# A change to a kernel

A Trainium2 kernel in raw Bass. Each change is traced through the code before it is run; then its result is given, and at the end why.

## The inputs

From the reference program:

~~~python
D_MODEL = 1024
BATCH = 1
SEQ = 512
DEPTH = 2
BLOCK = 128
A_HEADS = 8
A_HEAD_DIM = 64
A_WIDTH = A_HEADS * A_HEAD_DIM
DILATED = ((128, 1), (512, 4), (2048, 16))
B_WIDTH = D_MODEL - A_WIDTH
SCONV_WIDTH = 3
IN_SPLITS = (A_WIDTH, A_WIDTH, A_WIDTH, B_WIDTH, B_WIDTH, B_WIDTH)
IN_WIDTH = sum(IN_SPLITS)
RET_HEADS = 4
RET_KDIM = D_MODEL // RET_HEADS
RET_VDIM = 2 * D_MODEL // RET_HEADS
RET_CHUNK = 128
ROPE_BASE = 10000.0
D_FF = 2816
FFN_CONV_WIDTH = 3
EPS = 1e-6
N_EVEN = (DEPTH + 1) // 2
N_ODD = DEPTH // 2
HEAD_DIM = 64
NSA_HEADS = 8
NSA_KV_HEADS = 2
NSA_GROUP = NSA_HEADS // NSA_KV_HEADS
SB_HEADS = 8
CMP_BLOCK = 32
CMP_STRIDE = 16
SLC_BLOCK = 64
SLC_TOPK = 16
WINDOW = 512
WIN_QBLOCK = 128
SLC_QCHUNK = 64
SB_QBLOCK = 128
CONV_WIDTH = 3
ROPE_THETA = 10000.0
RMS_EPS = 1e-6
NEG_INF = -1e30
FORCE_BONUS = 1e4
NSA_WIDTH = NSA_HEADS * HEAD_DIM
KV_WIDTH = NSA_KV_HEADS * HEAD_DIM
SB_WIDTH = SB_HEADS * HEAD_DIM
IN_WIDTH_2 = sum(IN_SPLITS_2)
def setup_inputs(seed=0):
    out = dict(first_inputs(seed))
    for name, value in second_inputs(seed + 1).items():
        if name != "x":
            out[name + "_2"] = value
    return out
def setup_inputs(seed=0):
    import zlib
    import numpy as np
    out = dict(_drawn_inputs(seed))
    spreads = {}
    factors = {'even_q_gain': 8.0,
     'even_k_gain': 8.0,
     'ret_gn_gain': 5.057,
     'g_pre_mix_2': 2.805,
     'ck_pe_2': 8.0,
     'ck_b1_2': 26.536,
     'cv_pe_2': 8.0,
     'cv_b1_2': 35.29,
     'g_post_mix_2': 3.507,
     'g_pre_ffn_2': 3.097,
     'conv_b_2': 5.909,
     'g_post_ffn_2': 4.352}
    for name, (base, spread) in spreads.items():
        noise = np.random.default_rng([zlib.crc32(name.encode()), seed]).standard_normal(out[name].shape)
        drawn = base * np.exp(spread * noise) if base else spread * noise
        out[name] = jnp.asarray(drawn.astype(out[name].dtype))
    for name, factor in factors.items():
        out[name] = (out[name] * factor).astype(out[name].dtype)
    return out
~~~

## The kernel

This version passes the check below. Parts that the changes do not touch are left out, as marked.

~~~python
import math
from collections import namedtuple
from contextlib import ExitStack
import numpy as np
import concourse.bass as bass
from concourse import mybir
F32 = mybir.dt.float32
F32R = mybir.dt.float32r
I32 = mybir.dt.int32
ALU = mybir.AluOpType
ACT = mybir.ActivationFunctionType
AX = mybir.AxisListType
S = 512
NQ = 4
DT = 8
FT = 22
EPS = 1e-6
NEG = -1e30
RING = 4
# ... lines 20 to 32 left out
for _name, _n in (("ident", 128), ("ones", 128), ("tri", 128), ("neg", 128), ("rot", 128), ("blk", 2), ("mhalf", 64),
                  ("causal", 512), ("cadd", 124), ("c01", 124), ("invf", 1)):
    CST[_name] = _at
    _at += _n
# ... lines 37 to 42 stand in the diff
    def tell(self, *events, by=1):
        self.count += by
        for event in events:
            assert self.at.setdefault(event, self.count) == self.count, event
        return self.handle
class Queue:
    def __init__(self, engine):
        self.engine, self.seen = engine, {}
    def wait_ge(self, flag, event):
        if self.engine is None:
            return
        v = flag.at[event]
        if self.seen.get(id(flag), 0) < v:
            self.seen[id(flag)] = v
            self.engine.wait_ge(flag.handle, v)
# ... lines 58 to 85 left out
def weights(D):
# ... lines 87 to 94 left out
    def ffn(f):
        u = W.stationary(D[f"w_up{f}"], 0, [("up", f, "g")], 40)
        W.stationary(D[f"w_up{f}"], u, [("up", f, i) for i in range(5, 2 * FT)], DT)
        W.stationary(D[f"w_down{f}"], 0, [("down", f, j) for j in range(DT)], FT)
# ... lines 99 to 123 left out
class Kit:
# ... lines 125 to 135 left out
    def xh(self, j):
        return self.XH[:, j * S:(j + 1) * S]
    def xl(self, j):
        return self.XL[:, j * S:(j + 1) * S]
    def x(self, j):
        return self.X[:, j * S:(j + 1) * S]
    def tmp(self, i):
        return self.TMP[:, i * S:(i + 1) * S]
# ... lines 144 to 154 left out
    def cs(self, name, n=128):
        return self.C[:, CST[name]:CST[name] + n]
    def vec(self, name, i=0):
        return self.VC[:, VEC[name] + i:VEC[name] + i + 1]
    def up(self, i):
# ... lines 160 to 164 left out
    def bank(self, event):
        return self.BK[self.place.get(event, 0)]
def bc(ap, dims):
    return bass.AP(ap.tensor, ap.offset, [list(ap.ap[0])] + [list(d) for d in dims])
def memory(nc, ctx):
    K = Kit()
    def sb(name, n, dt=F32):
        return ctx.enter_context(nc.sbuf_tensor(name, [128, n], dt))
    K.X = sb("x", DT * S)
    at = nc.sbuf_base
    K.XH = sb("xh", DT * S, F32R)
    K.XM = nc.alloc_sbuf_tensor_at("xm", [128, DT * S], F32, offset=at)
    K.XL = sb("xl", DT * S, F32R)
    K.RB = sb("ring", RING * UNIT)
    K.WH = sb("wh", SPLIT * HALF, F32R)
    K.WL = sb("wl", SPLIT * HALF, F32R)
    at = nc.sbuf_base
    K.BIG = sb("big", 22528)
    K.BIGR = nc.alloc_sbuf_tensor_at("bigr", [128, 22528], F32R, offset=at)
    at = nc.sbuf_base
    K.PP = sb("pp", 10 * S)
    PPR = nc.alloc_sbuf_tensor_at("ppr", [128, 10 * S], F32R, offset=at)
    at = nc.sbuf_base
    K.TMP = sb("tmp", 5 * S)
    K.TMPR = nc.alloc_sbuf_tensor_at("tmpr", [128, 5 * S], F32R, offset=at)
    K.ROPE = sb("rope", 2 * S)
    K.RSB = sb("rs", S)
    K.C = sb("cst", NCST)
    K.SM = sb("sm", 256)
    K.VC = sb("vec", NVEC)
    K.BK = [ctx.enter_context(nc.psum_tensor(f"bank{i}", [128, 512], F32)) for i in range(8)]
    K.F = Flags(*[Flag(ctx.enter_context(nc.semaphore(f"s_{name}"))) for name in FLAGS])
    K.place = {}
    B, BR, PP = K.BIG, K.BIGR, K.PP
    K.Q = [K.big(j * S) for j in range(8)]
    K.VT = B[:, 4096:6144]
    K.BT = [K.big(6144 + j * S) for j in range(4)]
    K.DIL, K.RT = K.big(20640), K.bigr(21152)
    K.HL = PPR[:, 2048:2240]
    K.POSI = PP[:, 0:S].bitcast(I32)
    K.GA = [K.big(j * S) for j in range(16)]
    K.OA = [K.big(8192 + j * S) for j in range(16)]
    K.RQ = [K.big(16384 + j * S) for j in range(4)]
    K.RV = B[:, 18432:20480]
    K.WT = [K.big(20480 + j * S) for j in range(4)]
    K.cosr, K.sinr = PP[:, 2048:2560], PP[:, 2560:3072]
    K.NQT = [K.big(j * S) for j in range(4)]
    K.KSL, K.KWN, K.KC, K.VCB = K.big(2048), K.big(2560), K.big(3072, 544), K.big(3616, 544)
    K.kcr, K.vcr = (t.rearrange("p (n r) -> p n r", r=16) for t in (K.KC, K.VCB))
    K.TM = K.big(4160, 1120)
    K.tmq = K.TM.rearrange("p (q n) -> p q n", q=NQ)
    K.SBQ = [K.big(5280 + j * S) for j in range(4)]
    K.SBK = [K.big(7328 + j * S) for j in range(4)]
    K.SBV, K.CS = K.big(9376, 2048), K.big(19616, 1024)
    K.GM = [K.big(11424 + j * S) for j in range(16)]
    K.ropes = [K.KC[:, 16:528], *K.NQT, K.KSL, K.KWN]
    K.hid, K.gates = K.big(20640, 128), K.big(20896, 96)
    K.gv = K.gates.rearrange("p (q n) -> p q n", q=NQ)
    K.kcc, K.vcc = K.big(20992, 64), B[0:64, 21056:21184]
    off = {3: 0, 2: 128, 1: 384, 0: 768}
    K.SPB = [K.big(2048 + off[0]), K.big(3328 + off[0]), K.big(20640 + off[0]), K.CS[:, 0:512]]
    K.SPH = [{kt: K.bigr(o + off[kt], S - 128 * kt) for kt in (1, 2, 3)} for o in (2048, 3328, 20640)]
    K.SPH.append({1: K.bigr(20128, 384), 2: K.bigr(4608, 256), 3: K.bigr(20512, 128)})
    K.SPL = [{kt: K.TMPR[:, o + off[kt]:o + off[kt] + S - 128 * kt] for kt in (1, 2, 3)} for o in (0, 768, 1536)]
    K.SPL.append({1: K.bigr(21920, 384), 2: K.TMPR[:, 2304:2560], 3: K.bigr(22304, 128)})
    K.TN = K.bigr(4864, 256)
# ... lines 231 to 247 left out
        for m, parts in enumerate((((3, 1, 0),), ((3, 2, 0),), ((2, 1, 0), (0, 1, 384)), ((2, 2, 0), (0, 2, 384)),
                                   ((1, 1, 0), (1, 2, 256)))):
# ... lines 250 to 268 left out
GAIN = {("e",): ("even_norm", 0), ("f", 0): ("ffn_norm", 0), ("r",): ("odd_norm", 0), ("f", 1): ("ffn_norm", 8),
# ... lines 270 to 281 left out
def build(nc, D, out):
    with ExitStack() as ctx:
        K = memory(nc, ctx)
        K.D, K.out, K.W = D, out, weights(D)
# ... lines 286 to 291 left out
        def _(e):
            sync_program(e, Queue(e), K)
        @block.scalar
        def _(e):
            scalar_program(e, Queue(e), K)
        @block.vector
        def _(e):
            vector_program(e, Queue(e), K)
        @block.gpsimd
        def _(e):
            gpsimd_program(e, Queue(e), K)
        @block.tensor
        def _(e):
            tensor_program(e, Queue(e), K)
def sync_program(e, q, K):
    F, W = K.F, K.W
    e.dma_start(K.x(0), K.D["x"][:, 0:S]).then_inc(F.x0.tell("x", by=16), 16)
    for u, (src, width, pieces) in enumerate(W.units):
        if u >= RING:
            before = W.units[u - RING][2]
# ... lines 312 to 334 left out
def tensor_program(e, q, K):
    F, W, BK = K.F, K.W, K.BK
    vacated = {}
    at = [-1, 0]
    turn = [[5, 6, 7], 0]
    def empty(b):
        for flag, event in vacated.get(b, ()):
            q.wait_ge(flag, event)
    def next_bank():
        b = turn[0][turn[1] % len(turn[0])]
        turn[1] += 1
        return b
    def take():
        if at[1] == 0:
            at[0] += 1
        p, c = at[0], at[1]
        at[1] = (at[1] + 1) % 4
        return p, c
    def high(o, p, c, oh, start):
        if c == 0:
            q.wait_ge(F.hi, ("piece", p))
        e.matmul(o, K.wh(p, c * 128, 128), oh, start=start, stop=False, skip_group_check=True)
        if c == 0:
            q.wait_ge(F.lo, ("piece", p))
        e.matmul(o, K.wl(p, c * 128, 128), oh, start=False, stop=False, skip_group_check=True)
    def low(o, p, c, ol, stop, *events):
        m = e.matmul(o, K.wh(p, c * 128, 128), ol, start=False, stop=stop, skip_group_check=True)
        if c == 3:
            events += (("piece", p),)
        if events:
            m.then_inc(F.proj.tell(*events), 1)
    def xn(s):
        def oh(k):
            q.wait_ge(F.act, ("xh", s, k))
            return K.xh(k)
        def ol(k):
            q.wait_ge(F.dve, ("xl", s, k))
            return K.xl(k)
        return oh, ol
    def steps(key, nk, operand, freed, b=None, hooks={}):
        b = next_bank() if b is None else b
        K.place[key] = b
        for k in range(nk):
            oh = operand[0](k)
            if k == 0:
                empty(b)
            p, c = take()
            high(BK[b][:, :], p, c, oh, k == 0)
            low(BK[b][:, :], p, c, operand[1](k), k == nk - 1, *([("tile", *key)] if k == nk - 1 else []))
            if k in hooks:
                hooks[k]()
            if k < nk - 1:
                yield
        vacated[b] = [(freed, ("freed", *key))]
        yield
# ... lines 390 to 398 stand in the diff
                    K.place[(*key, m)] = b
                    vacated[b] = [(F.dve, ("freed", *key, m))]
                parts.append(take())
                high(BK[b][:, :], *parts[m], oh, k == 0)
            ol = operand[1](k)
            for m, b in enumerate(banks):
                low(BK[b][:, :], *parts[m], ol, k == nk - 1, *([("tile", *key, m)] if k == nk - 1 else []))
            if k in hooks:
                hooks[k]()
    def by_token(key, n, s, flag, hooks={}):
        for k in range(DT):
# ... lines 410 to 412 left out
            q.wait_ge(F.act, ("xh", s, k))
            q.wait_ge(F.dve, ("xl", s, k))
            for i in range(NQ):
# ... lines 416 to 425 left out
                events = [("tile", *key, i)] if k == DT - 1 else []
                if i == NQ - 1:
                    events.append(("piece", p))
                if events:
                    m.then_inc(F.proj.tell(*events), 1)
            if k in hooks:
                hooks[k]()
    def sums(s, slot, b=2, apart=None):
        q.wait_ge(F.pool if s in POOLED else F.dve, ("sq", s))
        q.wait_ge(F.cst, "cst")
        empty(b)
        vacated[b] = [(F.dve, ("ms", s))]
        for i in range(NQ):
            m = e.matmul(BK[b][:, i:i + 1], K.tmp(slot)[:, i * 128:(i + 1) * 128], K.cs("ones", 1), start=i == 0,
                         stop=apart is None and i == NQ - 1, skip_group_check=True)
        if apart is not None:
            q.wait_ge(F.act, ("sq", s, DT - 1))
            for i in range(NQ):
                m = e.matmul(BK[b][:, i:i + 1], K.tmp(apart)[:, i * 128:(i + 1) * 128], K.cs("ones", 1), start=False,
                             stop=i == NQ - 1, skip_group_check=True)
        m.then_inc(F.stat.tell(("sums", s)), 1)
    def spread(s, at, b, freed, event):
        q.wait_ge(F.pool, ("rsn", s))
        empty(b)
        vacated[b] = [(freed, event)]
        for i in range(NQ):
            m = e.matmul(BK[b][:, i * 128:(i + 1) * 128], bc(K.SM[:, at + i:at + i + 1], [[0, 128]]), K.cs("ident"),
                         start=True, stop=True, skip_group_check=True)
        m.then_inc(F.stat.tell(("spread", s)), 1)
    def norm(s, first=1, second=3):
        return {first: lambda: sums(s, (DT - 1) % 3), second: lambda: spread(s, 224, 3, F.act, ("rs", s))}
    def square_sums(j):
        q.wait_ge(F.act, ("qksq", j))
        for i in range(NQ):
            m = e.matmul(BK[4][:, 16 * i + 2 * j:16 * i + 2 * j + 2], K.tmp(j % 5)[:, i * 128:(i + 1) * 128],
                         K.cs("blk", 2), start=j == 0 and i == 0, stop=j == 7, skip_group_check=True)
        m.then_inc(F.stat.tell(("qksq", j)), 1)
    def fills(gens):
        gens = list(gens)
        def fill(n):
            while n > 0 and gens:
                try:
                    next(gens[0])
                    n -= 1
# ... lines 470 to 476 stand in the diff
            if t < n:
                if steps[t].early is not None:
                    cmp_turn(L[1], steps[t].early)
                for pair in steps[t].pairs:
                    for i, u in enumerate(pair):
# ... lines 482 to 486 left out
                        m = e.matmul(BK[i][:, u.at:u.at + w], u.q[r, u.qt * 128:w], u.k[r, 0:w], start=True, stop=True,
                                     skip_group_check=True)
# ... lines 489 to 493 left out
            if 0 <= t - 2 < n:
                for i in range(2):
                    q.wait_ge(F.dve, ("p", L, t - 2, i))
                    empty(2 + i)
                    for pair in steps[t - 2].pairs:
                        u = pair[i]
                        for c in range(u.at, u.at + (u.qt + 1) * 128, 128):
                            m = e.transpose(BK[2 + i][:, c:c + 128], K.pr(2 * (t - 2) + i)[:, c:c + 128], K.cs("ident"))
                    m.then_inc(F.attn.tell(("turned", L, t - 2, i)), 1)
                    vacated[2 + i] = [(F.act, ("pt", L, t - 2, i))]
# ... lines 504 to 510 stand in the diff
                    e.matmul(BK[4][:, :], K.vcc, K.cp(step.cmp)[0:64, :], start=True, stop=False,
                             skip_group_check=True).then_inc(F.attn.tell(("cmpv", L[1], step.cmp)), 1)
                q.wait_ge(F.act, step.pairs[0][0].vready)
                for pair in step.pairs:
                    for kt in range(pair[0].qt + 1):
                        for i, u in enumerate(pair):
                            q.wait_ge(F.act, ("pt", L, t - 3, i))
                            c = u.at + kt * 128
                            m = e.matmul(BK[4][u.base:u.base + 64, u.qt * 128:(u.qt + 1) * 128], u.v(kt),
                                         K.pt(2 * (t - 3) + i)[:, c:c + 128], start=u.start and kt == 0,
# ... lines 521 to 527 stand in the diff
        q.wait_ge(F.dve, ("cmp", l))
        empty(b)
        for i in range(NQ):
            c0 = (4 * j + i) * 64
            m = e.transpose(BK[b][0:64, i * 128:(i + 1) * 128], K.CS[:, c0:c0 + 64], K.cs("ident"))
        m.then_inc(F.attn.tell(("ct", l, j)), 1)
        vacated[b] = [(F.act, ("ct", l, j))]
# ... lines 535 to 548 left out
    m.then_inc(F.attn.tell("qkrow"), 1)
    fill = fills(steps(("ec", i), DT, xn(s), F.dve) for i in range(12))
    fill(8)
    q.wait_ge(F.act, "qkrow")
    for n, j in enumerate((0, 4, 1, 5, 2, 6, 3, 7)):
        b = n % 4
        empty(b)
        p, c = take()
# ... lines 557 to 559 left out
        m = e.matmul(BK[b][:, :], K.wh(p, c * 128, 128), K.RT, start=True, stop=True)
        if c == 3:
            m.then_inc(F.proj.tell(("piece", p), ("sel", j)), 1)
# ... lines 563 to 572 stand in the diff
    def mixed_low(k):
        q.wait_ge(F.dve, ("ol", "e", k))
        return K.bigr(12288 + k * S)
# ... lines 576 to 578 left out
    def hidden(f):
        def oh(k):
            q.wait_ge(F.act, ("hh", f, k))
            return K.bigr(k * S)
        def ol(k):
            q.wait_ge(F.dve, ("hl", f, k))
            return K.bigr((FT + k) * S)
        return oh, ol
# ... lines 587 to 600 stand in the diff
        for part in range(2):
            tile(("rqk", h, 2 * which + part), DT, xn(s), F.dve)
    def ret_stats(h):
        sums(("rh", h), 4, b=4)
    def ret_spread(h):
        spread(("rh", h), 64, 4, F.dve, ("of", h, 3))
    last = [turn[0][(turn[1] - 1 - i) % 6] for i in range(6)]
    group(("r", "g"), DT, xn(s), sorted((4, 5, 6, 7), key=lambda b: -last.index(b)), norm(s))
    turn[0] = [5, 6, 7]
    by_token(("rv", 0), 512, s, F.act)
    for h in range(4):
        for kt in range(NQ):
            w = S - kt * 128
            empty(kt)
            for part in range(2):
                for which in range(2):
                    q.wait_ge(F.pool, ("rot", h, which, part))
                m = e.matmul(BK[kt][:, 0:w], K.RQ[2 + part][:, kt * 128:(kt + 1) * 128], K.RQ[part][:, kt * 128:S],
                             start=part == 0, stop=part == 1)
            m.then_inc(F.attn.tell(("rs", h, kt)), 1)
# ... lines 621 to 638 left out
    def gated(k):
        q.wait_ge(F.act, ("oh", k))
        return K.bigr(k * S)
    def gated_low(k):
        q.wait_ge(F.dve, ("ol", k))
# ... lines 644 to 649 left out
    ffn(1, False)
    for l in range(2):
        s = ("n", l)
        def rotated(r):
            b = 2 + (r + 1) % 2
            q.wait_ge(F.dve, ("ra", l, r))
            empty(b)
# ... lines 657 to 663 stand in the diff
        tile(("n", l, 6), DT, xn(s), F.dve)
        rotated(2)
        rotated(3)
        tile(("n", l, 7), DT, xn(s), F.dve)
        rotated(4)
        turn[0] = [5, 6, 7]
        for i in range(2):
# ... lines 671 to 673 left out
            else:
                q.wait_ge(F.dve, ("freed", "n", l, "g", 1))
            q.wait_ge(F.dve, ("pe", l))
            empty(i)
            for part in range(2):
                u = W.raws["w1", l, 2 * i + part]
                q.wait_ge(K.landed(u), ("unit", u))
                for n in range(16):
                    for kv in range(2):
                        r = slice(64 * kv, 64 * kv + 64)
                        m = e.matmul(BK[i][r, 32 * part:32 * part + 32], K.slot(u)[r, n * 64:(n + 1) * 64],
                                     c[r, 2 * part:2 * part + 32, n], start=part == 0 and n == 0, stop=n == 15,
                                     skip_group_check=True)
                m.then_inc(F.attn.tell(("cmp", l, i, part), ("unit", u)), 1)
# ... lines 688 to 691 left out
        def compressed():
            w2 = K.VC[:, VEC["w2"] + 128 * l:VEC["w2"] + 128 * l + 128]
            for kv in range(2):
# ... lines 695 to 698 left out
                e.matmul(BK[4][r, 0:31], w2[r, 0:64], K.hid[r, 64:95], start=True, stop=True,
                         skip_group_check=True).then_inc(F.attn.tell(("kc", l, kv)), 1)
                q.wait_ge(F.act, ("gel", l, 1))
                empty(5 + kv)
                e.matmul(BK[5 + kv][32 * kv:32 * kv + 31, 0:64], K.hid[r, 96:127], w2[r, 64:128], start=True, stop=True,
                         skip_group_check=True).then_inc(F.attn.tell(("vc", l, kv)), 1)
# ... lines 705 to 707 left out
        q.wait_ge(F.act, ("kcc", l))
        for g in range(4):
# ... lines 710 to 713 left out
            for i in range(NQ):
                c0 = (g % 2 * 4 + i) * 64
                m = e.matmul(BK[b][:, c0:c0 + 64], K.NQT[g][:, i * 128:(i + 1) * 128], K.kcc, start=True, stop=True,
                             skip_group_check=True)
            if g % 2:
                m.then_inc(F.attn.tell(("cmps", l, b)), 1)
                vacated[b] = [(F.dve, ("cs", l, b))]
        for j in range(8):
# ... lines 722 to 728 stand in the diff
            r, b = slice(64 * kv, 64 * kv + 64), n % 4
            q.wait_ge(F.dve, ("freed", "sb", l, 4 + j))
            empty(b)
            e.matmul(BK[b][:, 0:S - kt * 128], K.SBK[j][r, kt * 128:(kt + 1) * 128], K.SBQ[j][r, kt * 128:S], start=True,
                     stop=True, skip_group_check=True).then_inc(F.attn.tell(("z", l, n)), 1)
        def sb_acc(n):
# ... lines 735 to 745 left out
            for k2 in range(kt + 1, 4):
                w2 = S - k2 * 128
                e.matmul(BK[b][:, w - w2:w], K.TN[:, 128:256], K.SPH[m][k2], start=False, stop=False, skip_group_check=True)
                i = e.matmul(BK[b][:, w - w2:w], K.TN[:, 128:256], K.SPL[m][k2], start=False, stop=True,
                             skip_group_check=True)
            i.then_inc(F.attn.tell(("acc", l, n)), 1)
            vacated[b] = [(F.act, ("w", l, n))]
        def sb_pv(n):
            j, kt, kv = n // 8, 3 - n % 8 // 2, n % 2
            h, base = 2 * j + kv, 64 * kv
# ... lines 756 to 767 stand in the diff
                sb_z(2 * t + 1)
            fill(2)
            if 0 <= t - 1 < 16:
                sb_acc(2 * t - 2)
                sb_acc(2 * t - 1)
            fill(2)
            if 0 <= t - 2 < 16:
# ... lines 775 to 781 stand in the diff
        def merged_low(k):
            q.wait_ge(F.dve, ("yl", l, k))
            return K.bigr((8 + k) * S)
        both = xn(("y", l))
# ... lines 786 to 793 left out
def scalar_program(e, q, K):
    F, W, BK = K.F, K.W, K.BK
    nxt = [0]
    def hi_to(p):
        while nxt[0] <= min(p, len(W.pieces) - 1):
# ... lines 799 to 807 left out
            e.activation(K.wh(i, 0, w), K.raw(i), ACT.Copy, bias=0.0, scale=1.0).then_inc(F.hi.tell(("piece", i)), 1)
    def hi_for(key):
        hi_to(W.ahead(key))
    def prescale(s, j):
        e.activation(K.xh(j), K.x(j), ACT.Copy, bias=0.0, scale=K.vec(GAIN[s][0], GAIN[s][1] + j)).then_inc(
            F.act.tell(("xh", s, j)), 1)
    def square(s, j, src):
        e.activation(K.tmp(j % 3), src, ACT.Square, bias=0.0, scale=1.0).then_inc(F.act.tell(("sq", s, j)), 1)
    def rs_row(s):
        q.wait_ge(F.stat, ("spread", s))
        e.activation(K.RSB[:, :], BK[3][:, :], ACT.Copy, bias=0.0, scale=1.0).then_inc(F.act.tell(("rs", s)), 1)
    def group(key, n, feed, hooks={}, nk=DT, ahead=3):
        for k in range(ahead):
            feed(k)
        for k in range(nk):
            if ahead == 3:
                hi_to(W.first[key] + ((k + 1) * n - 1) // 4 + 3)
            if k + ahead < DT:
                feed(k + ahead)
            hi_to(W.first[key] + ((k + 1) * n - 1) // 4 + 3)
            if k in hooks:
                hooks[k]()
    def nothing(j):
# ... lines 831 to 836 left out
    def by_token(key, n, dst, s, accum=None, hooks={}):
# ... lines 838 to 910 left out
    def qk_high():
        q.wait_ge(F.pool, "qkrs")
        q.wait_ge(F.dve, "qkzero")
        e.activation(bc(K.HL, [[48, 4], [1, 16]]), bc(K.SM[:, 64:128], [[16, 4], [1, 16]]), ACT.Copy, bias=0.0,
                     scale=1.0).then_inc(F.act.tell("qkhigh"), 1)
# ... lines 916 to 947 left out
    def ffn(f, late, feed):
# ... lines 949 to 998 left out
    def ret_square(h):
        for m in range(4):
            q.wait_ge(F.dve, ("oa", h, m))
            e.activation(K.tmp(1 + m), K.OA[4 * h + m], ACT.Square, bias=0.0, scale=1.0).then_inc(F.act.tell(("rsq", h, m)), 1)
    def ret_out(h, m):
        q.wait_ge(F.dve, ("og", h, m))
        e.activation(K.bigr((4 * h + m) * S), K.tmp(m), ACT.Copy, bias=0.0, scale=1.0).then_inc(
# ... lines 1006 to 1008 left out
    for h in range(4):
        for m in range(4):
            hi_for(("rg", h, m))
            q.wait_ge(F.dve, ("freed", "rg", h, m))
            e.activation(K.GA[4 * h + m], K.GA[4 * h + m], ACT.Silu, bias=0.0, scale=1.0).then_inc(
# ... lines 1014 to 1019 left out
    group(("ro", "g"), 3, nothing, {5 + m: lambda m=m: ret_out(3, m) for m in range(4)}, 16)
    residual(("ro",), ("f", 1))
    ffn(1, False, nothing)
    residual(("down", 1), ("n", 0))
    def post(s, key):
        for j in range(DT):
            hi_for((*key, j))
            q.wait_ge(F.proj, ("tile", *key, j))
# ... lines 1028 to 1044 stand in the diff
        for i in range(5, 8):
            hi_for(("n", l, i))
        for i in range(2):
            q.wait_ge(F.attn, ("cmp", l, i, 1))
            e.activation(K.hb(i), BK[i][:, 0:64], ACT.Copy, bias=0.0, scale=1.0).then_inc(F.act.tell(("hb", l, i)), 1)
# ... lines 1050 to 1052 left out
            e.activation(K.hid[:, 64 + 32 * i:95 + 32 * i], K.hid[:, 32 * i:32 * i + 31], ACT.Gelu_apprx_tanh,
                         bias=K.SM[:, 160 + i:161 + i], scale=1.0).then_inc(F.act.tell(("gel", l, i)), 1)
        def compressed():
            for kv in range(2):
# ... lines 1057 to 1059 left out
                e.activation(K.vcc[r, 64 * kv:64 * kv + 64], BK[5 + kv][r, 0:64], ACT.Copy, bias=0.0,
                             scale=1.0).then_inc(F.act.tell(("vcc", l, kv), *([("vcc", l)] if kv else [])), 1)
            q.wait_ge(F.dve, ("zero", l))
            e.activation(K.kcc[0:64, 0:31], BK[4][0:64, 0:31], ACT.Copy, bias=0.0, scale=1.0).then_inc(
                F.act.tell(("kc0", l)), 1)
            e.activation(K.kcc[64:128, 32:63], BK[4][64:128, 0:31], ACT.Copy, bias=0.0, scale=1.0).then_inc(
# ... lines 1066 to 1068 left out
        q.wait_ge(F.act, ("freed", "tm", l, 3))
        e.activation(K.gv, K.tmq[:, :, 256:280], ACT.Exp, bias=0.0, scale=-1.0).then_inc(F.act.tell(("gexp", l)), 1)
        q.wait_ge(F.dve, ("csub", l))
        c2d = bc(K.CS, [[32, 32], [1, 31]])
        e.activation(c2d, c2d, ACT.Exp, bias=0.0, scale=1.0).then_inc(F.act.tell(("cexp", l)), 1)
# ... lines 1074 to 1082 left out
        for t in range(18):
            pair = (2 * t, 2 * t + 1)
            kt = 3 - t % 4
            if t < 16:
                if t and (t - 1) % 4 < 3:
                    for n in (2 * t - 2, 2 * t - 1):
# ... lines 1089 to 1092 left out
                        e.activation(K.SPH[m % 4][kt1], K.pr(n)[:, 0:S - kt1 * 128], ACT.Copy, bias=0.0, scale=1.0).then_inc(
                            F.act.tell(("sph", l, n)), 1)
                for n in pair:
                    a = K.pr(n)[:, 0:S - kt * 128]
                    q.wait_ge(F.dve, ("zmin", l, n))
                    e.activation(a, a, ACT.Exp, bias=0.0, scale=1.0).then_inc(F.act.tell(("zexp", l, n)), 1)
                for n in pair:
                    a = K.pr(n)[:, 0:S - kt * 128]
                    q.wait_ge(F.act, ("zexp", l, n))
                    e.activation(a, a, ACT.Ln, bias=K.cs("ones", 1), scale=1.0).then_inc(F.act.tell(("zln", l, n)), 1)
            merge_to(fill_nsa(22) + 4 * (t + 1))
            if 0 <= t - 1 < 16:
                for n in (2 * t - 2, 2 * t - 1):
# ... lines 1106 to 1109 left out
                    e.activation(K.pt(n)[:, 0:w], BK[n % 4][:, 0:w], ACT.Exp, bias=0.0, scale=1.0).then_inc(
# ... lines 1111 to 1114 left out
            if 0 <= t - 2 < 16 and (t - 2) % 4 == 3:
                j = (t - 2) // 4
                q.wait_ge(F.attn, ("pv", l, 2 * t - 3))
                e.activation(K.SBQ[j], BK[4][:, :], ACT.Copy, bias=0.0, scale=1.0).then_inc(F.act.tell(("os", l, j)), 1)
        split(("y", l), [(K.SBQ[j], F.act, ("os", l, j)) for j in range(4)], 4)
        for m in range(DT):
            for i in range(2):
                q.wait_ge(F.dve, ("freed", "gm", l, m + 8 * i))
                e.activation(K.GM[m + 8 * i], K.GM[m + 8 * i], ACT.Sigmoid, bias=0.0, scale=1.0).then_inc(
                    F.act.tell(("sig", l, m + 8 * i)), 1)
            hi_for(("y", l, 2 * m + 1))
# ... lines 1126 to 1133 stand in the diff
    def lo_to(p):
        while nxt[0] <= min(p, len(W.pieces) - 1):
            i = nxt[0]
            nxt[0] += 1
# ... lines 1138 to 1143 left out
    def prescale(s, j):
        q.wait_ge(F.act, ("xh", s, j))
        e.scalar_tensor_tensor(out=K.xl(j), in0=K.x(j), scalar=K.vec(GAIN[s][0], GAIN[s][1] + j),
                               in1=K.xh(j).bitcast(F32), op0=ALU.mult, op1=ALU.subtract).then_inc(
            F.dve.tell(("xl", s, j)), 1)
    def add_squares(s, j, final):
        q.wait_ge(F.act, ("sq", s, j))
        if j > 1:
            q.wait_ge(F.dve, ("sqa", s, j - 1))
        e.tensor_tensor(K.tmp(j % 3), K.tmp(j % 3), K.tmp((j - 1) % 3), ALU.add).then_inc(
            F.dve.tell(("sqa", s, j), *([("sq", s)] if j == final else [])), 1)
    def mean_square(s, n, b=2, width=NQ):
        q.wait_ge(F.stat, ("sums", s))
        e.tensor_scalar(K.SM[:, 0:width], BK[b][:, 0:width], 1.0 / n, EPS, ALU.mult, ALU.add).then_inc(
            F.dve.tell(("ms", s)), 1)
    def group(key, n, feed, hooks={}, nk=DT, ahead=3):
        for k in range(ahead):
            feed(k)
        for k in range(nk):
            if k + ahead < DT:
                feed(k + ahead)
            lo_to(W.first[key] + ((k + 1) * n - 1) // 4 + 3)
            if k in hooks:
                hooks[k]()
    def nothing(j):
        pass
    def norm(s):
        return {1: lambda: mean_square(s, DT * 128)}
# ... lines 1172 to 1177 left out
        e.tensor_tensor(dst, K.bank(key)[:, :], K.RSB[:, :], ALU.mult).then_inc(F.dve.tell(("freed", *key), *events), 1)
    def by_token(key, hooks={}):
# ... lines 1180 to 1226 left out
        key = ("e", "g", j) if j < 3 else ("e", j)
# ... lines 1228 to 1275 left out
    def sconv(f):
        j, part = f // 3, f % 3
        c, t = K.tmp(2 * j % 4), K.tmp((2 * j + 1) % 4)
        w = [K.vec("sconv", 3 * j + n) for n in range(3)]
        key = ("ec", f)
# ... lines 1281 to 1287 left out
            e.tensor_tensor(c, c, K.bank(key)[:, :], ALU.mult).then_inc(F.dve.tell(("freed", *key)), 1)
# ... lines 1289 to 1301 left out
            e.tensor_tensor(K.BT[j], t, K.bank(key)[:, :], ALU.mult).then_inc(F.dve.tell(("freed", *key), ("bt", j)), 1)
    done = [0]
# ... lines 1304 to 1336 left out
    def ffn(f, late, feed):
# ... lines 1338 to 1402 left out
    def rotate(h, which):
        keys = [("r", "g", 2 * which + i) if h == 0 else ("rqk", h, 2 * which + i) for i in range(2)]
        for i in range(2):
            q.wait_ge(F.proj, ("tile", *keys[i]))
        if h or which:
            q.wait_ge(F.pool, ("rot", h if which else h - 1, 1 - which, 1))
        if h and which == 0:
# ... lines 1410 to 1420 stand in the diff
            e.tensor_scalar(K.SM[:, 148 + i:149 + i], K.SM[:, 144 + i:145 + i], -1.0 / 512, None, ALU.mult).then_inc(
                F.dve.tell(("mean", h, i)), 1)
            v = K.RV[:, i * S:(i + 1) * S]
            q.wait_ge(F.dve, ("mean", h, i))
            e.tensor_scalar(v, v, K.SM[:, 148 + i:149 + i], None, ALU.add).then_inc(F.dve.tell(("rvc", h, i)), 1)
    def ret_out(h, m):
        n = 4 * h + m
        if m == 0:
            q.wait_ge(F.stat, ("spread", ("rh", h)))
# ... lines 1430 to 1435 left out
        e.tensor_tensor(K.tmp(m), K.tmp(m), K.GA[n], ALU.mult).then_inc(F.dve.tell(("og", h, m)), 1)
    def ret_low(h, m):
        n = 4 * h + m
        q.wait_ge(F.act, ("oh", n))
        e.tensor_tensor(K.bigr(8192 + n * S), K.tmp(m), K.bigr(n * S).bitcast(F32), ALU.subtract).then_inc(
# ... lines 1441 to 1448 left out
    q.wait_ge(F.act, ("rs", s))
    e.tensor_tensor(K.cosr, K.cosr, K.RSB[:, :], ALU.mult).then_inc(F.dve.tell("cosr"), 1)
    e.tensor_tensor(K.sinr, K.sinr, K.RSB[:, :], ALU.mult).then_inc(F.dve.tell("sinr"), 1)
    q.wait_ge(F.dve, "sinr")
    by_token(("rv", 0), {0: lambda: rotate(0, 0), 1: lambda: rotate(0, 1)})
    centre(0)
    for h in range(4):
# ... lines 1456 to 1466 left out
        for m in range(4):
            q.wait_ge(F.act, ("rsq", h, m))
            if m:
                if m > 1:
                    q.wait_ge(F.dve, ("rsa", h, m - 1))
                e.tensor_tensor(K.tmp(1 + m), K.tmp(1 + m), K.tmp(m), ALU.add).then_inc(
# ... lines 1473 to 1485 left out
    ffn(1, False, nothing)
    residual(("down", 1), ("n", 0))
    XM = [K.XM[:, j * S:(j + 1) * S] for j in range(DT)]
    def post(s, key, M):
        for j in range(DT):
            lo_for((*key, j))
            if 0 < j < DT - 1:
                add_squares(s, j, DT - 2)
# ... lines 1494 to 1509 stand in the diff
                prescale(nxt, j)
        return feed
    for l in range(2):
        s = ("n", l)
        q.wait_ge(F.proj, ("tile", "down", 1 + l, DT - 1))
# ... lines 1515 to 1519 left out
        def rope(r):
            q.wait_ge(F.attn, ("rot", l, r))
            e.tensor_tensor(K.tmp(2 * r % 4 + 1), BK[2 + (r + 1) % 2][:, :], K.ROPE[:, S:2 * S], ALU.mult).then_inc(
# ... lines 1523 to 1525 left out
            e.tensor_tensor(K.ropes[r], K.tmp(2 * r % 4), K.tmp(2 * r % 4 + 1), ALU.add).then_inc(
# ... lines 1527 to 1648 left out
        for m in range(DT):
            lo_for(("y", l, 2 * m))
            for i in range(2):
# ... lines 1652 to 1656 left out
                e.tensor_tensor(g, g, K.bank(key)[:, :], ALU.mult).then_inc(F.dve.tell(("freed", *key)), 1)
            q.wait_ge(F.dve, ("freed", "y", l, 2 * m + 1))
            e.tensor_tensor(K.GM[m], K.GM[m], K.GM[m + 8], ALU.add).then_inc(F.dve.tell(("yab", l, m)), 1)
            q.wait_ge(F.act, ("yh", l, m))
            e.tensor_tensor(K.bigr((8 + m) * S), K.GM[m], K.bigr(m * S).bitcast(F32), ALU.subtract).then_inc(
                F.dve.tell(("yl", l, m)), 1)
        M = K.GM[8:16]
        post(("p", l, "m"), ("wo", l), M)
# ... lines 1665 to 1675 stand in the diff
    q.wait_ge(F.dve, ("m", s, 7))
    e.tensor_tensor(K.x(7), K.x(7), XM[7], ALU.add).then_inc(F.dve.tell(("x", "end", 7)), 1)
def gpsimd_program(e, q, K):
    F = K.F
    def root(s, at, width=NQ):
        q.wait_ge(F.dve, ("ms", s))
# ... lines 1682 to 1687 stand in the diff
    e.tensor_tensor(K.SM[:, 64:128], K.SM[:, 0:64], K.cs("mhalf", 64), ALU.pow).then_inc(F.pool.tell("qkrs"), 1)
    root(("f", 0), 224)
    def rotate(h, which):
        for i, op in ((0, ALU.subtract), (1, ALU.add)):
            q.wait_ge(F.dve, ("rt", h, which, 2 * i + 1))
            if h:
                q.wait_ge(F.attn, ("rs", h - 1, 3))
            e.tensor_tensor(K.RQ[2 * which + i], K.tmp(2 * i), K.tmp(2 * i + 1), op).then_inc(
# ... lines 1696 to 1705 left out
    def add_squares(s, j):
        if j:
            q.wait_ge(F.act, ("sq", s, j))
            if j > 1:
                q.wait_ge(F.pool, ("sqa", s, j - 1))
            e.tensor_tensor(K.tmp(j % 3), K.tmp(j % 3), K.tmp((j - 1) % 3), ALU.add).then_inc(
                F.pool.tell(("sqa", s, j), *([("sq", s)] if j == DT - 1 else [])), 1)
    for l in range(2):
        s = ("n", l)
        def rope(r):
            q.wait_ge(F.dve, ("ra", l, r))
            q.wait_ge(F.attn, ("rot", l, r))
            e.tensor_tensor(K.tmp(2 * r % 4), K.tmp(2 * r % 4), K.ROPE[:, 0:S], ALU.mult).then_inc(
# ... lines 1719 to 1725 left out
        for t in range(18):
# ... lines 1727 to 1733 left out
            if 0 <= t - 1 < 16:
                for n in (2 * t - 2, 2 * t - 1):
                    a = K.pt(n)[:, 0:128]
# ... lines 1737 to 1747 stand in the diff
def constants():
    p = np.arange(128)
    c = np.zeros((128, NCST), np.float32)
# ... lines 1751 to 1753 left out
    put("ident", np.eye(128))
    put("ones", np.ones((128, 128)))
# ... lines 1756 to 1810 left out
def kernel(**inputs):
# ... lines 1812 to 1846 left out
    parts = [wq[:, 0:256], wk[:, 0:256]]
# ... lines 1848 to 1887 left out
~~~

## The check

Each version is built for the chip and then run in the instruction-level simulator with its race detector on. The run must end, and the outputs must be finite and agree with the reference within bounds. A version can fail by a data race, a semaphore race, a deadlock, NaN or inf, wrong values, a read of memory that it has not written, or a refusal by the build. The simulator fills memory that was never written with NaN and refuses most reads of bytes that still belong to an earlier tile.

## Change 1, to the kernel above

~~~diff
--- before.py
+++ after.py
@@ -37,6 +37,8 @@
 NCST = _at
 FLAGS = ("proj", "stat", "attn", "hi", "act", "lo", "dve", "pool", "land0", "land1", "land2", "land3",
          "x0", "first", "x1", "x2", "x3", "x4", "gain", "cst", "vec", "pos", "dil", "ret", "out")
+def half(ap, a):
+    return ap[:, a * S // 2:(a + 1) * S // 2]
 class Flag:
     def __init__(self, handle):
         self.handle, self.count, self.at = handle, 0, {}
@@ -390,9 +392,25 @@
     def tile(key, nk, operand, freed, hooks={}):
         for _ in steps(key, nk, operand, freed, None, hooks):
             pass
-    def group(key, nk, operand, banks, hooks):
+    def group(key, nk, operand, banks, hooks, border=False):
         for k in range(nk):
-            oh, parts = operand[0](k), []
+            parts = []
+            if border and k == 0:
+                s = ("f", key[1]) if key[0] == "up" else key[:2]
+                for a in range(2):
+                    q.wait_ge(F.act, ("xh", s, 0, a))
+                    for m, b in enumerate(banks):
+                        if a == 0:
+                            empty(b)
+                            K.place[(*key, m)] = b
+                            vacated[b] = [(F.dve, ("freed", *key, m))]
+                            parts.append(take())
+                        high(half(BK[b], a), *parts[m], half(K.xh(0), a), a == 0)
+                ol = operand[1](k)
+                for m, b in enumerate(banks):
+                    low(BK[b][:, :], *parts[m], ol, False)
+                continue
+            oh = operand[0](k)
             for m, b in enumerate(banks):
                 if k == 0:
                     empty(b)
@@ -470,7 +488,7 @@
                 except StopIteration:
                     gens.pop(0)
         return fill
-    half = [None]
+    held = [None]
     def soft(L, steps, fill, upto):
         n = len(steps)
         for t in range(n + 3):
@@ -504,7 +522,7 @@
             fill(each // 2)
             if 0 <= t - 3 < n:
                 step = steps[t - 3]
-                q.wait_ge(F.act, half[0])
+                q.wait_ge(F.act, held[0])
                 if step.cmp is not None:
                     q.wait_ge(F.act, ("ct", L[1], step.cmp))
                     q.wait_ge(F.act, ("vcc", L[1]))
@@ -521,7 +539,7 @@
                                          stop=u.stop and kt == u.qt, skip_group_check=True)
                 m.then_inc(F.attn.tell(("values", L, t - 3)), 1)
                 if step.done is not None:
-                    half[0] = step.done
+                    held[0] = step.done
     def cmp_turn(l, j):
         b = next_bank()
         K.place["ct", l, j] = b
@@ -563,10 +581,10 @@
         else:
             m.then_inc(F.proj.tell(("sel", j)), 1)
         vacated[b] = [(F.dve, ("qk", j))]
-    half[0] = "qkrow"
+    held[0] = "qkrow"
     vacated[4] = []
     soft(("e", 0), even_steps(K), fill, fill_even)
-    vacated[4] = [(F.act, half[0])]
+    vacated[4] = [(F.act, held[0])]
     def mixed(k):
         q.wait_ge(F.act, ("oh", "e", k))
         return K.bigr(8192 + k * S)
@@ -587,14 +605,32 @@
     def ffn(f, late):
         s = ("f", f)
         turn[0] = [0, 1, 4, 5, 6, 7]
-        group(("up", f, "g"), DT, xn(s), [next_bank() for _ in range(5)], {} if late else norm(s))
+        group(("up", f, "g"), DT, xn(s), [next_bank() for _ in range(5)], {} if late else norm(s), late)
         for i in range(5, 2 * FT):
             tile(("up", f, i), DT, xn(s), F.dve, norm(s, 0, 2) if late and i == 5 else {})
         for j in range(DT):
             tile(("down", f, j), FT, hidden(f), F.dve)
     def post(s):
-        sums(s, 6 % 3, apart=7 % 3)
-        spread(s, 64, 3, F.dve, ("added", s))
+        q.wait_ge(F.dve, ("sq", s))
+        empty(2)
+        empty(3)
+        for i in range(NQ):
+            e.matmul(BK[2 + i // 2][:, i:i + 1], K.tmp(6 % 3)[:, i * 128:(i + 1) * 128], K.cs("ones", 1), start=i % 2 == 0,
+                     stop=False, skip_group_check=True)
+        q.wait_ge(F.act, ("sq", s, DT - 1))
+        for i in range(NQ):
+            m = e.matmul(BK[2 + i // 2][:, i:i + 1], K.tmp(7 % 3)[:, i * 128:(i + 1) * 128], K.cs("ones", 1), start=False,
+                         stop=i % 2 == 1, skip_group_check=True)
+            if i % 2:
+                m.then_inc(F.stat.tell(("sums", s, i // 2)), 1)
+        for i in range(NQ):
+            if i % 2 == 0:
+                q.wait_ge(F.pool, ("rsn", s, i // 2))
+            m = e.matmul(BK[2 + i // 2][:, i * 128:(i + 1) * 128], bc(K.SM[:, 64 + i:65 + i], [[0, 128]]), K.cs("ident"),
+                         start=True, stop=True, skip_group_check=True)
+            if i % 2:
+                m.then_inc(F.stat.tell(("spread", s, i // 2)), 1)
+        vacated[2] = vacated[3] = [(F.act, ("rs", s))]
     ffn(0, False)
     s = ("r",)
     def ret_qk(h, which):
@@ -657,7 +693,7 @@
             e.matmul(BK[b][:, :], K.cs("rot"), K.tmp(2 * r % 4), start=True, stop=True).then_inc(F.attn.tell(("rot", l, r)), 1)
             vacated[b] = [(F.dve, ("rb", l, r))]
         turn[0] = [0, 1, 4, 5, 6, 7]
-        group(("n", l, "g"), DT, xn(s), [next_bank() for _ in range(5)], {} if l else norm(s))
+        group(("n", l, "g"), DT, xn(s), [next_bank() for _ in range(5)], {} if l else norm(s), l == 1)
         tile(("n", l, 5), DT, xn(s), F.dve, norm(s, 0, 4) if l else {})
         rotated(0)
         rotated(1)
@@ -722,7 +758,7 @@
             tile(("sb", l, j), DT, xn(s), F.dve)
         by_token(("sbv", l), 512, s, F.act)
         fill = fills(steps(("gm", l, j), DT, xn(s), F.dve) for j in range(16))
-        half[0] = ("kcc", l)
+        held[0] = ("kcc", l)
         soft(("n", l), nsa_steps(K, l), fill, fill_nsa)
         def sb_z(n):
             j, kt, kv = n // 8, 3 - n % 8 // 2, n % 2
@@ -756,12 +792,12 @@
             q.wait_ge(F.pool, ("w", l, n))
             q.wait_ge(F.act, ("freed", "sbv", l, 3))
             if kt == 3:
-                q.wait_ge(F.act, half[0])
+                q.wait_ge(F.act, held[0])
             e.matmul(BK[4][base:base + 64, kt * 128:S], K.SBV[:, kt * S + h * 64:kt * S + (h + 1) * 64],
                      K.pt(n)[:, 0:S - kt * 128], start=kt == 3, stop=kt == 0,
                      skip_group_check=True).then_inc(F.attn.tell(("pv", l, n)), 1)
             if kt == 0 and kv == 1:
-                half[0] = ("os", l, j)
+                held[0] = ("os", l, j)
         for t in range(16 + 2):
             if t < 16:
                 sb_z(2 * t)
@@ -775,7 +811,7 @@
                 sb_pv(2 * t - 4)
                 sb_pv(2 * t - 3)
         fill(10 ** 6)
-        vacated[4] = [(F.act, half[0])]
+        vacated[4] = [(F.act, held[0])]
         def merged(k):
             q.wait_ge(F.act, ("yh", l, k))
             return K.bigr(k * S)
@@ -1028,17 +1064,31 @@
             if j >= 3:
                 q.wait_ge(F.dve, ("sqa", s, j - 2))
             square(s, j, K.bank((*key, j))[:, :])
-    def post_feed(s):
+    def half_row(s, a):
+        q.wait_ge(F.stat, ("spread", s, a))
+        q.wait_ge(F.dve, ("m", s, 0, a))
+        e.activation(half(K.RSB, a), half(BK[2 + a], a), ACT.Copy, bias=0.0, scale=1.0).then_inc(
+            F.act.tell(("rsh", s, a), *([("rs", s)] if a else [])), 1)
+    def post_feed(s, before):
         def feed(j):
-            q.wait_ge(F.dve, ("x", s, j))
-            prescale(s, j)
+            if j == 0:
+                for a in range(2):
+                    half_row(before, a)
+                    q.wait_ge(F.dve, ("x", s, 0, a))
+                    e.activation(half(K.xh(0), a), half(K.x(0), a), ACT.Copy, bias=0.0,
+                                 scale=K.vec(GAIN[s][0], GAIN[s][1])).then_inc(
+                        F.act.tell(("xh", s, 0, a), *([("xh", s, 0)] if a else [])), 1)
+            else:
+                q.wait_ge(F.dve, ("x", s, j))
+                prescale(s, j)
             if j >= 3:
                 q.wait_ge(F.pool, ("sqa", s, j - 2))
             square(s, j, K.x(j))
         return feed
     for l in range(2):
         s = ("n", l)
-        group(("n", l, "g"), 5, post_feed(s) if l else nothing, {} if l else {3: lambda: rs_row(s)})
+        group(("n", l, "g"), 5, post_feed(s, ("p", 0, "f")) if l else nothing,
+              {} if l else {3: lambda: rs_row(s)})
         if l:
             hi_for(("n", l, 5))
             rs_row(s)
@@ -1126,8 +1176,10 @@
             q.wait_ge(F.dve, ("yab", l, m))
             e.activation(K.bigr(m * S), K.GM[m], ACT.Copy, bias=0.0, scale=1.0).then_inc(F.act.tell(("yh", l, m)), 1)
         post(("p", l, "m"), ("wo", l))
-        ffn(2 + l, True, post_feed(("f", 2 + l)))
+        ffn(2 + l, True, post_feed(("f", 2 + l), ("p", l, "m")))
         post(("p", l, "f"), ("down", 2 + l))
+    for a in range(2):
+        half_row(("p", 1, "f"), a)
 def vector_program(e, q, K):
     F, W, BK = K.F, K.W, K.BK
     nxt = [0]
@@ -1410,11 +1462,11 @@
             q.wait_ge(F.dve, ("rsa", h - 1, 3))
             if h > 1:
                 q.wait_ge(F.act, ("oh", 4 * h - 5))
-        for i, (half, c) in enumerate(((0, K.cosr), (1, K.sinr), (0, K.sinr), (1, K.cosr))):
+        for i, (part, c) in enumerate(((0, K.cosr), (1, K.sinr), (0, K.sinr), (1, K.cosr))):
             events = [("rt", h, which, i)]
             if i == 3:
                 events += [("freed", *key) for key in keys]
-            e.tensor_tensor(K.tmp(i), K.bank(keys[half])[:, :], c, ALU.mult).then_inc(F.dve.tell(*events), 1)
+            e.tensor_tensor(K.tmp(i), K.bank(keys[part])[:, :], c, ALU.mult).then_inc(F.dve.tell(*events), 1)
     def centre(h):
         for i in range(NQ):
             q.wait_ge(F.act, ("freed", "rv", h, i))
@@ -1494,16 +1546,29 @@
             q.wait_ge(F.act, ("sq", s, j))
             e.tensor_scalar(M[j], K.bank((*key, j))[:, :], 1.0, None, ALU.mult).then_inc(
                 F.dve.tell(("freed", *key, j)), 1)
-        mean_square(s, DT * 128)
+        for a in range(2):
+            q.wait_ge(F.stat, ("sums", s, a))
+            e.tensor_scalar(K.SM[:, 2 * a:2 * a + 2], BK[2 + a][:, 2 * a:2 * a + 2], 1.0 / (DT * 128), EPS, ALU.mult,
+                            ALU.add).then_inc(F.dve.tell(("ms", s, a)), 1)
+    def half_scale(s, key, M, gain, a):
+        q.wait_ge(F.stat, ("spread", s, a))
+        q.wait_ge(F.dve, ("freed", *key, DT - 1))
+        e.scalar_tensor_tensor(out=half(M[0], a), in0=half(M[0], a), scalar=gain, in1=half(BK[2 + a], a), op0=ALU.mult,
+                               op1=ALU.mult).then_inc(F.dve.tell(("m", s, 0, a), *([("m", s, 0)] if a else [])), 1)
     def post_feed(s, key, M, gain, gi, nxt):
         def feed(j):
-            q.wait_ge(F.stat, ("spread", s))
             if j == 0:
-                q.wait_ge(F.dve, ("freed", *key, DT - 1))
-            e.scalar_tensor_tensor(out=M[j], in0=M[j], scalar=K.vec(gain, gi + j), in1=BK[3][:, :], op0=ALU.mult,
-                                   op1=ALU.mult).then_inc(F.dve.tell(("m", s, j), *([("added", s)] if j == DT - 1 else [])), 1)
-            q.wait_ge(F.dve, ("m", s, j))
-            e.tensor_tensor(K.x(j), K.x(j), M[j], ALU.add).then_inc(F.dve.tell(("x", nxt, j)), 1)
+                for a in range(2):
+                    half_scale(s, key, M, K.vec(gain, gi), a)
+                    q.wait_ge(F.dve, ("m", s, 0, a))
+                    e.tensor_tensor(half(K.x(0), a), half(K.x(0), a), half(M[0], a), ALU.add).then_inc(
+                        F.dve.tell(("x", nxt, 0, a)), 1)
+            else:
+                q.wait_ge(F.act, ("rs", s))
+                e.scalar_tensor_tensor(out=M[j], in0=M[j], scalar=K.vec(gain, gi + j), in1=K.RSB[:, :], op0=ALU.mult,
+                                       op1=ALU.mult).then_inc(F.dve.tell(("m", s, j)), 1)
+                q.wait_ge(F.dve, ("m", s, j))
+                e.tensor_tensor(K.x(j), K.x(j), M[j], ALU.add).then_inc(F.dve.tell(("x", nxt, j)), 1)
             if j:
                 prescale(nxt, j - 1)
             if j == DT - 1:
@@ -1665,11 +1730,14 @@
         ffn(2 + l, True, post_feed(("p", l, "m"), ("wo", l), M, "g_post_mix_2", 8 * l, ("f", 2 + l)))
         post(("p", l, "f"), ("down", 2 + l), XM)
     s = ("p", 1, "f")
-    q.wait_ge(F.stat, ("spread", s))
-    q.wait_ge(F.dve, ("freed", "down", 3, DT - 1))
     for j in range(DT):
-        e.scalar_tensor_tensor(out=XM[j], in0=XM[j], scalar=K.vec("g_post_ffn_2", 8 + j), in1=BK[3][:, :], op0=ALU.mult,
-                               op1=ALU.mult).then_inc(F.dve.tell(("m", s, j)), 1)
+        if j == 0:
+            for a in range(2):
+                half_scale(s, ("down", 3), XM, K.vec("g_post_ffn_2", 8), a)
+        else:
+            q.wait_ge(F.act, ("rs", s))
+            e.scalar_tensor_tensor(out=XM[j], in0=XM[j], scalar=K.vec("g_post_ffn_2", 8 + j), in1=K.RSB[:, :], op0=ALU.mult,
+                                   op1=ALU.mult).then_inc(F.dve.tell(("m", s, j)), 1)
         if j % 2:
             q.wait_ge(F.dve, ("m", s, j - 1))
             e.tensor_tensor(K.x(j - 1), K.x(j - 1), XM[j - 1], ALU.add).then_inc(F.dve.tell(("x", "end", j - 1)), 1)
@@ -1682,6 +1750,11 @@
         q.wait_ge(F.cst, "cst")
         e.tensor_tensor(K.SM[:, at:at + width], K.SM[:, 0:width], K.cs("mhalf", width), ALU.pow).then_inc(
             F.pool.tell(("rsn", s)), 1)
+    def half_roots(s):
+        for a in range(2):
+            q.wait_ge(F.dve, ("ms", s, a))
+            e.tensor_tensor(K.SM[:, 64 + 2 * a:66 + 2 * a], K.SM[:, 2 * a:2 * a + 2], K.cs("mhalf", 2), ALU.pow).then_inc(
+                F.pool.tell(("rsn", s, a)), 1)
     s = ("e",)
     root(s, 224)
     q.wait_ge(F.dve, "qkms")
@@ -1737,11 +1810,11 @@
                     q.wait_ge(F.act, ("w", l, n))
                     e.affine_select(out=a, in_=a, pattern=[[1, 128]], compare_op=ALU.is_gt, fill=0.0, base=0,
                                     channel_multiplier=-1).then_inc(F.pool.tell(("w", l, n)), 1)
-        root(("p", l, "m"), 64)
+        half_roots(("p", l, "m"))
         for j in range(DT):
             add_squares(("f", 2 + l), j)
         root(("f", 2 + l), 224)
-        root(("p", l, "f"), 64)
+        half_roots(("p", l, "f"))
     for j in (1, 3, 5):
         q.wait_ge(F.dve, ("m", ("p", 1, "f"), j))
         e.tensor_tensor(K.x(j), K.x(j), K.XM[:, j * S:(j + 1) * S], ALU.add).then_inc(F.pool.tell(("x", "end", j)), 1)
~~~

### Trace

1. Hunks in order.
   - A module-level `half(ap, a)` selects columns 256a to 256a+255.
   - PE `group` gains `border`: step k=0 is split by column half, over five banks.
   - The list `half` becomes `held` in the PE program.
   - PE `ffn` and the ("n", l, "g") group pass `border`. PE `post` is rewritten over banks 2 and 3, with split sums and spreads.
   - ACT gains `half_row` (RSB from BK[2+a]), and `post_feed` splits j=0. Two `half_row` calls are added at the end.
   - DVE `rotate` renames a loop variable. DVE `post`, the new `half_scale`, `post_feed` and the tail are split. j≥1 now reads RSB instead of BK[3].
   - Pool gains `half_roots`, replacing `root(("p", l, ...), 64)`.

2. Name shadowing. Could a local `half` hide the new function? The printed list uses in `soft`, `sb_pv` and the `vacated[4]` lines all become `held`, and the `rotate` loop variable becomes `part`, with `keys[part]`. No printed local `half` remains. Closed.

3. `border` in `group`, first trip. For key ("up", 2, "g"), s = ("f", 2); for ("n", 1, "g"), s = ("n", 1). Both match the scalar `post_feed` events `("xh", s, 0, a)`. At a=0 each of five banks is emptied, its place recorded, a piece column taken, and `high(..., start=True)` writes columns 0:256. At a=1 start is False on columns 256:512. Does the second half add to stale data? The Trainium skill's PSUM page says `first_mm` clears the bits of the whole 2 KiB bank on the quadrants written, so half 1 finds clear bits and overwrites; the wl matmul then accumulates. `low` covers all 512 columns with start False, when every bit is set. Values are right.

4. Pieces and hooks in that branch. Five takes at k=0 give piece p columns 0 to 3, then p+1 column 0. `low` adds the ("piece", p) event at c==3, after both halves of the high products, so the slot is not released early. `continue` skips the hook at k=0, but border is true only where hooks is {}: late in `ffn`, and l==1 for ("n", l, "g"). At k=1 to 7 the old path runs, and k=7 tells the tile events. Closed.

5. PE `post` sums. i=0,1 go to BK[2] columns 0,1; i=2,3 to BK[3] columns 2,3. start is True at i=0 and i=2, False at 1 and 3, where cleared bits give an overwrite. The second loop adds tmp(1) with start False. i=1 tells ("sums", s, 0) and i=3 tells ("sums", s, 1). DVE reads `BK[2 + a][:, 2 * a:2 * a + 2]`, the same columns. While DVE reads BK[2], PE may write BK[3]: different banks. Matmuls complete in program order, so an increment on the odd i covers the even one.

6. Spread. For a=0 PE waits pool ("rsn", s, 0), which waits dve ("ms", s, 0), so the DVE read of BK[2] has ended. i=0,1 write columns 0:256 of BK[2]; i=2,3 write 256:512 of BK[3]. `half(BK[2 + a], a)` reads exactly these. SM columns: DVE writes 2a:2a+2, Pool writes 64+2a:66+2a, PE reads 64+i. Pool reading 0:2 beside DVE writing 2:4 touches disjoint bytes. The dropped cst waits are covered by much earlier waits on these engines.

7. Bank conflict between ACT and DVE on the spread? `half_scale` on DVE reads BK[2+a]; `half_row` waits `("m", s, 0, a)` before reading the same bank. When DVE moves to BK[3], ACT is on BK[2]. j≥1 reads only RSB. Both banks are vacated by act ("rs", s), told at a=1; that count includes the a=0 increment and each ACT read follows the DVE one. The next `sums` and `spread` call `empty(2)` and `empty(3)`. No overlap.

8. RSB reuse. Does `half_row` overwrite values still being read? It waits dve ("m", s, 0, a), later on the one DVE counter than the printed RSB multiplies. Going forward, `rs_row` for ("f", 2) writes RSB only after stat ("spread", ("f", 2)). That follows pool ("sq", ...), then act square 7, then dve ("x", ..., 7), then the last RSB read at j=7. ACT also waits on x 7 in feed(7). Any RSB reader in left-out code is unknown here.

9. XM aliases XH. At j=0, a=0, DVE scales half 0 of XM[0], adds it into x(0), tells ("x", nxt, 0, 0), and only then ACT writes xh(0) half 0. Half 1 of XM[0] is untouched until its own turn. `prescale(nxt, 0)` on DVE waits ("xh", s, 0), told at a=1, so both halves exist. ACT's `square(s, 0, K.x(0))` follows both x waits and writes tmp(0), whose PE sums ended before the spreads it waited on. tmp(1) is safe likewise.

10. Cycle search. DVE feed(0) waits the spreads and ("freed", *key, 7). ACT feed(0) waits spread, m and x. DVE feed(1) waits act ("rs", s), told inside ACT feed(0). Neither waits on PE's new group. PE waits xh halves and hi/lo pieces p, p+1. The early `empty(3)` in `post` waits on an earlier reader of the bank, likely one issued before the mean squares and independent of the new sums. No cycle appears.

11. Removed events. ("added", s), ("x", nxt, 0), ("sums", s), ("spread", s), ("rsn", s) and ("ms", s) vanish for the p norms. Printed consumers use the split names; `sums(s, ..)` and `spread(s, ..)` still serve the other norms with their own events. Pool's `add_squares` waits only on sq and sqa.

12. The tail. DVE scales XM[0] by halves and tells ("m", s, 0) at a=1; j=1 waits act rs, which the two added ACT `half_row` calls supply. x(0) is added at j=1 after ("m", s, 0). Pool's j=1,3,5 events remain.

13. Legality. `half_scale` has one PSUM input and SBUF for the rest; PSUM writes are fp32 from PE; Pool touches only SBUF; each matmul stays in one bank.

14. Weighing. The riskiest new access is ACT and DVE sharing banks 2 and 3; `q.wait_ge(F.dve, ("m", s, 0, a))` closes it. The split high product is closed by the bank-wide clear. No fault was found, so the forecast is a pass, with residual risk in left-out lines.

Verdict before the run: it passes the check (chance of passing: 87 in 100).

### Result

The version passed the check. It also gave the right result on a Trainium2 chip.

## Why change 1 passed

A near version failed with a data race:

~~~text
PsumBankConflict: PSUM bank conflict (core 0): DVE READ(bank2) and the earlier Activation READ(bank2) both use PSUM bank 2, partitions 0-31, and nothing orders them: the earlier instruction is Activation instruction #1284 and engine DVE is only synchronized with Activation instructions through #1283.
Prior Instruction I-5222 : ACT Activation wait:S[s_stat]>=29 out=[dt.float32@rs_set:[[512, 128], [1, 256]]] in=[dt.float32@bank2_set:[[512, 128], [1, 256]], 0, 1, 0] func=ActivationFunctionType.Copy  update:S[s_act]++1
[cut]
~~~

From that version to this one:

~~~diff
--- before.py
+++ after.py
@@ -406,5 +406,5 @@
                             vacated[b] = [(F.dve, ("freed", *key, m))]
                             parts.append(take())
-                        high(half(BK[b], a), *parts[m], half(K.xh(0), a), True)
+                        high(half(BK[b], a), *parts[m], half(K.xh(0), a), a == 0)
                 ol = operand[1](k)
                 for m, b in enumerate(banks):
@@ -1067,4 +1067,5 @@
     def half_row(s, a):
         q.wait_ge(F.stat, ("spread", s, a))
+        q.wait_ge(F.dve, ("m", s, 0, a))
         e.activation(half(K.RSB, a), half(BK[2 + a], a), ACT.Copy, bias=0.0, scale=1.0).then_inc(
             F.act.tell(("rsh", s, a), *([("rs", s)] if a else [])), 1)
~~~

The easiest place to break is the shared read of banks 2 and 3. Each spread half is read by DVE in `half_scale` and by ACT in `half_row`, and both wait for `("spread", s, a)`. That orders them after PE but not against each other. `q.wait_ge(F.dve, ("m", s, 0, a))` makes ACT read a bank only after DVE has finished with it.

The near version lacks that line. Its message names an Activation Copy of 256 columns from `bank2_set` into `rs_set`, waiting only on `s_stat`: `half_row` with a = 0. The DVE partner is likely the `half_scale` read of bank 2, since the DVE instruction is not printed. The rule comes from the message and the PSUM page: two engines in one bank and quadrant conflict even when both read.

The near version also passed `True` in `high` for both halves. By the PSUM page's bank-wide clear of written bits, the second half's start would make `low` overwrite the first half's high products. `a == 0` prevents this. Its effect alone was not run, as the report shows only the conflict.

The trace in hindsight. The forecast was right. Step 7 decided it: it asked whether ACT and DVE meet in a bank and closed that with the wait which the near version lacks. Step 3 closed the other differing line by the bank-wide clear. Step 10 rested partly on a guess about who last read bank 3, and steps 2 and 8 left unprinted uses of `half` and of RSB open. The pass settles these for the checker, and the correct result on the chip agrees.

To carry over. When a PSUM row is to be both used directly by DVE and copied out by ACT, check for a wait between the two reads, not only on the PE write. When a matmul is split by columns within one bank and a later matmul adds to both parts, check that only the first part starts the group.
